# Two transformer layers with attention, gated mixing and feed-forward blocks

A Trainium2 kernel in raw Bass, and a series of changes to it. Each change is traced through the code, then its result is given.

The kernel walks a list of stages; each stage has panels of 512 output columns, and each panel is summed over chunks of four weight tiles. The sync engine loads weight chunks into four `raw` slots, the scalar and vector engines split them into `whi` and `wlo`, and the tensor engine multiplies them with the high and low parts of the activations. Panels alternate between PSUM banks 0 to 3 and 4 to 7: an unpaired panel uses the first two banks of its half, or all four if its kind is in `WIDE`, while a paired panel uses all four and keeps a second partial sum that `cross_out` copies to `full`. The vector engine's `evac` turns the sums into `full` or another buffer such as `h`, from which the scalar, vector and Pool engines produce the next operands. Every engine replays the same panel order with its own `Counts`, and cumulative semaphore counts order them.

## The inputs

The reference program's inputs, by name, type and shape:

~~~text
x: float32 [1, 256, 2048]
positions: int32 [1, 256]
norm_mix: float32 [1, 2048]
norm_mlp: float32 [1, 2048]
final_norm: float32 [2048]
sb_w_qkv: float32 [1, 2048, 6144]
sb_w_o: float32 [1, 2048, 2048]
hg_w_in: float32 [0, 2048, 8192]
hg_lb_logits: float32 [1, 2048]
hg_g_norm: float32 [0, 128]
hg_w_o: float32 [0, 2048, 2048]
mla_w_dkv: float32 [0, 2048, 1344]
mla_q_norm: float32 [0, 768]
mla_kv_norm: float32 [0, 512]
mla_w_uq: float32 [0, 768, 3072]
mla_w_ukv: float32 [0, 512, 4096]
mla_w_o: float32 [0, 2048, 2048]
mlp_w1: float32 [1, 2048, 8192]
mlp_w2: float32 [1, 8192, 2048]
meta_tokens_2: float32 [16, 2048]
norm_mix_g_2: float32 [2048]
w_in_2: float32 [2048, 12288]
b_gate_2: float32 [4096]
pool_w_2: float32 [4, 512, 512]
pool_scale_2: float32 [2048]
conv_w_2: float32 [3, 2048]
conv_out_w_2: float32 [2048, 2048]
w_o_2: float32 [2048, 2048]
norm_ffn_g_2: float32 [2048]
w_gate_up_2: float32 [2048, 11264]
w_down_2: float32 [5632, 2048]
norm_final_g_2: float32 [2048]
~~~

## The kernel

This version passes the check below. Parts that the changes do not touch are left out, as marked.

~~~python
from contextlib import ExitStack
import concourse.bass as bass
from concourse import mybir
ALU = mybir.AluOpType
ACT = mybir.ActivationFunctionType
F32 = mybir.dt.float32
F32R = mybir.dt.float32r
P = 128
D = 2048
NT = D // P
T = 256
MT = T // P
M = 16
TW = M + T
HD = 128
HEADS = D // HD
GH = 4
KT = 4
PW = 512
JT = PW // P
CH = D // (KT * P)
D_FF = 4 * D
FFN = 5632
WINDOWS = (2, 4, 8, 16)
EPS = 1e-6
QK_SCALE = HD ** -0.5
RAW = 4
UK = 2
UNITS = KT // UK
SPLIT = 4
AHEAD = SPLIT
PIECES = NT // UK
X_PARTS = ((0, 1), (1, 2), (2, 3), (3, 4), (4, 6), (6, 8))
KINDS = {
# ... lines 35 to 60 left out
TWO_PARTS = dict(act=1, mid=1)
WIDE = dict([(f"u{g}", (M + 1 - w) // 2 * 2) for g, w in enumerate(WINDOWS)] + [("gc", M - 2), ("vv", M - 2)])
NORM_AT = (2, 3, 5)
NORM_CHUNK = 2
H_TURNS = ((0, 0), (0, 1), (0, 2), (1, 0))
NAMES = ("chunk", "full", "act", "low", "pool", "mid", "sq")
class Panel:
    def __init__(self, kind, weight, row0, col, chunks=CH, tile0=0, src=None, needs=None, pairs=False):
        self.kind, self.weight, self.row0, self.col = kind, weight, row0, col
        self.chunks, self.tile0, self.src, self.needs = chunks, tile0, src, needs
        self.pairs = pairs
    def counts(self):
        more = TWO_PARTS if self.pairs else {}
        return {k: KINDS[self.kind].get(k, 0) + more.get(k, 0) for k in NAMES}
ATTN = Panel("attn", None, 0, None)
class Stage:
    def __init__(self, name, iters, panels, index=None, norm=None, order=None, attn=None):
        self.name, self.iters, self.panels, self.norm = name, iters, panels, norm
        self.order = order or [(k, c) for k, p in enumerate(panels) for c in range(p.chunks)]
        self.attn = attn
        self.index = index or (lambda i, k: i * len(panels) + k)
def attn_steps(st, q):
    if st.attn is None:
        return []
    steps = [(g, st.attn + q - (8 * g + 4)) for g in range(HEADS // GH)]
    return [(g, s) for g, s in steps if 0 <= s <= 8]
def attn_over(st, q):
    return st.attn is None or st.attn + q - (8 * (HEADS // GH - 1) + 4) > 8
class Counts:
    def __init__(self):
        self.n = {k: 0 for k in NAMES}
        self.i, self.per = None, None
    def at(self, name, more=0):
        v = self.n[name] + more
        return v if self.i is None else self.i * self.per[name] + v
# ... lines 96 to 114 left out
def make_stages():
    stages = []
    c = Counts()
    ready = {}
    def add(name, iters, panels, makes=None, norm=None, index=None):
        assert norm is None or iters == 1
        stages.append(Stage(name, iters, panels, index, norm))
        made = []
        for i in range(iters):
            for p in panels:
                c.n["chunk"] += p.chunks
                c.closed(p)
                if makes and p.kind in makes:
                    made.append(c.n["low"])
        ready[name] = made
        return made
    add("q", 1, [Panel("q", "w_qkv", 0, lambda i, g=g: g * PW, src="A", pairs=g >= 1) for g in range(4)], ("q",))
    kv = []
    o_ready = []
    for g in range(4):
        kv.append(Panel("k", "w_qkv", 0, lambda i, g=g: D + g * PW, src="A"))
        kv.append(Panel("v", "w_qkv", 0, lambda i, g=g: 2 * D + g * PW, src="A"))
    stages.append(Stage("kv", 1, kv, attn=0))
    for kind in ("k", "v", "k", "attn", "v", "k", "attn", "v", "k", "attn", "v", "attn"):
        c.event(kind)
        if kind == "attn":
            o_ready.append(c.n["low"])
    c.n["chunk"] += len(kv) * CH
    ready["kv"] = o_ready
    add("w_o", 1, [Panel("res", "w_o1", 0, lambda i, g=g: g * PW, src="B", needs="kv", pairs=g >= 2)
                   for g in range(4)], ("res",))
    stages[-1].order = ([(0, 0), (0, 1), (0, 2), (1, 0), (1, 1), (1, 2), (0, 3), (1, 3)] +
                        [(k, ch) for k in (2, 3) for ch in range(CH)])
    stages[-1].attn = len(kv) * CH
    for f in range(D_FF // D):
        if f == 0:
            add("w1_0", 1, [Panel("relu2", "w1", 0, lambda i, g=g: g * PW, src="C", needs="w_o", pairs=True)
                            for g in range(4)],
                ("relu2",), norm=0)
        else:
            add(f"w1_{f}", 2, [Panel("relu2", "w1", 0, lambda i, f=f, h=h: f * D + i * 2 * PW + h * PW, src="C",
                                     needs="w_o", pairs=True) for h in range(2)], ("relu2",))
        kind = "res2" if f == D_FF // D - 1 else "add"
        add(f"w2_{f}", 2, [Panel(kind, "w2", f * D, lambda i, h=h: i * 2 * PW + h * PW, src="B", needs=f"w1_{f}",
                                            pairs=True) for h in range(2)], (kind,))
    add("u", 1, [Panel(f"u{g}", "w_in", 0, lambda i, g=g: g * PW, src="A", needs="w2_3") for g in range(4)],
        ("u0", "u1", "u2", "u3"), norm=1)
    def loop2(name, kind, weight, col0, src, needs=None, pairs=False, **kw):
        add(name, 2, [Panel(kind, weight, 0, lambda i, h=h: col0 + i * 2 * PW + h * PW, src=src, needs=needs,
                            pairs=pairs) for h in range(2)], (kind,), **kw)
    loop2("ga", "ga", "w_in", 4 * D, "A", pairs=True)
    add("pw", 1, [Panel("pw", "pool_w", g * PW, lambda i: 0, chunks=1, tile0=g * JT, src="B", needs="u",
                         pairs=True)
                  for g in range(4)])
    loop2("gc", "gc", "w_in", 2 * D, "A")
    loop2("vv", "vv", "w_in", 3 * D, "A")
    loop2("gb", "gb", "w_in", 1 * D, "A", pairs=True)
    loop2("gbr", "gbr", "w_in", 5 * D, "A", pairs=True)
    add("co", 1, [Panel("co", "conv_out_w", 0, lambda i, g=g: g * PW, src="B", needs="gb", pairs=True)
                  for g in range(4)], ("co",))
    loop2("wo2", "resb", "w_o2", 0, "C", "co", pairs=True)
    def gate_up(name, d, n, j0=0, norm=None):
        return add(name, n, [Panel("gate", "w_gate_up", 0, lambda i: (d + i) * PW, src="B", needs="wo2", pairs=True),
                             Panel("up", "w_gate_up", 0, lambda i: FFN + (d + i) * PW, src="B", needs="wo2",
# ... lines 179 to 194 left out
def build(nc, x, meta, norm_mix, norm_mlp, final_norm, w_qkv, w_o1, w1, w2, norm_mix_2, w_in, b_gate,
# ... lines 196 to 200 left out
    with ExitStack() as ctx:
        top = [(nc.sbuf_base + 63) // 64 * 64]
        arena_bytes = 0
        def place(name, shape, dt=F32, at=None):
            size = 4
            for s in shape[1:]:
# ... lines 207 to 212 left out
        def sem(name):
            return ctx.enter_context(nc.semaphore(name))
# ... lines 215 to 245 left out
        G, _ = place("G", [P, NT, TW])
# ... lines 247 to 269 left out
        ctx.enter_context(nc.sbuf_tensor("arena", [P, arena_bytes // 4], F32))
        ps = ctx.enter_context(nc.psum_tensor("ps", [P, 8, 512], F32))
        V_MIX, V_MLP, V_FIN1, V_MIX2, V_FFN2, V_PS = (NT * i for i in range(6))
        V_BG, V_CV, V_END = 6 * NT, 8 * NT, 11 * NT
# ... lines 274 to 343 left out
        def cast(ap):
            return ap.bitcast(F32)
        def gain(v0, j):
            return vec[:, bass.ds(v0 + j * JT, JT)].unsqueeze(2).to_broadcast([P, JT, T])
        def rows(r, n):
            return r.unsqueeze(1).to_broadcast([P, JT, n])
        def tiles(buf, j, lo=0, n=T):
            return buf[:, bass.ds(j * JT, JT), lo:lo + n]
        def by_turns(row):
            return row.rearrange("p (a n) -> p n a", a=2)
        def parts_by_turns(rows_):
            return rows_.rearrange("p c (a n) -> p c n a", a=2)
        def in_halves(cols):
            return cols.rearrange("p b (a n) -> p b a n", a=2)
        def narrow(half):
            return ps[:, 4 * half:4 * half + 2, :].rearrange("p b (t n a) -> p (b t) a n", t=2, a=2)
        def token_bank(bank):
            return ps[:, bank, :].rearrange("p (n a) -> p a n", a=2)
        def two_halves(row):
            return row.rearrange("p (a n) -> p a n", a=2)
        def paired(half, part):
            return ps[:, 4 * half:4 * half + 4, part * T:(part + 1) * T]
        def turned(half, part):
            return paired(half, part).rearrange("p b (n a) -> p b a n", a=2)
        def wide(half, lo):
            return ps[:, 4 * half:4 * half + 4, lo:TW].rearrange("p b (n a) -> p b a n", a=2)
        def x_bank(i):
            return ps[:, (2, 3, 6, 7)[i % 4], :].rearrange("p (t n) -> p t n", t=UK)
        def x_part(i):
            return next(n for n, (a, b) in enumerate(X_PARTS) if a <= i < b)
        def x_full_at(i):
            return full[:, UK * (i % 2):UK * (i % 2) + UK, :]
# ... lines 376 to 409 left out
            def body(st, i):
                for k, c in st.order:
                    p = st.panels[k]
                    src = dram[p.weight]
                    n = cnt.n["chunk"]
                    if n < CH and st.iters == 1:
                        if n > 0:
                            load_x(n + 2)
                        load_halves(n)
                        cnt.n["chunk"] += 1
                        continue
                    if n == RAW:
                        load_vectors()
                    if st.iters > 1 or n >= RAW:
                        sp.wait_ge(w_lo, cnt.at("chunk", 1 - RAW) * UNITS)
                    if st.name == "dn_2" and k == 0 and c == 0:
                        sp.dma_start(g_rows[:], norm_final_2.unsqueeze(0).to_broadcast([P, D])).then_inc(g_landed, 16)
                    r = p.row0 + c * KT * P
                    sp.dma_start(raw[:, n % RAW],
                                 src[r:r + KT * P, bass.ds(p.col(i), PW)].rearrange("(t p) n -> p t n", p=P)
                                 ).then_inc(raw_landed[n % RAW], 16)
                    cnt.n["chunk"] += 1
# ... lines 432 to 449 left out
        def unit_of(n, u):
            return (n * UNITS + u) % SPLIT
# ... lines 452 to 459 left out
        def _(act):
# ... lines 461 to 481 left out
            def piece_hi(i):
                act.wait_ge(x_full, i + 1)
                act.activation(a_hi[:, i * UK:(i + 1) * UK, M:TW], x_full_at(i), ACT.Copy).then_inc(x_hi, 1)
            def piece_out(i):
                act.activation(h[:, i * UK:(i + 1) * UK, :], x_bank(i), ACT.Copy).then_inc(x_out, 1)
            def first_panel():
                split_unit(0)
                act.wait_ge(x_full, 1)
                piece_out(0)
                split_unit(1)
# ... lines 492 to 506 left out
                for part in x_landed:
                    act.wait_ge(part, 16)
                act.activation(x_sq[:, m, :], x_tok[:, m, :], ACT.Square,
                               accum_out=stat[:, m:m + 1]).then_inc(ssq_ready, 1)
            def cross_out(p, half):
                if p.pairs:
                    act.wait_ge(w_used, cnt.at("chunk") * UNITS)
                    act.wait_ge(full_ready, cnt.at("full"))
                    act.wait_ge(low_done, cnt.at("low"))
                    if p.kind == "pw":
                        act.wait_ge(act_done, cnt.at("act"))
                    act.activation(in_halves(full[:]), turned(half, 1), ACT.Copy).then_inc(act_done, 1)
            def evac(p, j):
                kind, two = p.kind, int(bool(p.pairs))
                dst = {"q": tiles(b_hi, j), "k": k_hi[:], "v": v_hi[:], "res": tiles(c_hi, j),
                       "res2": tiles(a_hi, j, M), "up": tiles(d_hi, j), "relu2": tiles(b_hi, j), "co": tiles(c_hi, j), "resb": tiles(b_hi, j),
                       "gb": tiles(b_hi, j), "attn": tiles(b_hi, j),
                       "u0": tiles(b_hi, j), "u1": tiles(b_hi, j), "u2": tiles(b_hi, j), "u3": tiles(b_hi, j)}
                if kind == "fin":
                    act.wait_ge(full_ready, cnt.at("full", 1))
                    for m in range(MT):
                        last = act.activation(y_sq[:, m], y_tok[:, m, j * PW:(j + 1) * PW], ACT.Square,
                                              accum_out=sq[:, m, j:j + 1])
                    last.then_inc(act_done, 1)
                    return
                if not KINDS[kind].get("act"):
                    return
                act.wait_ge(full_ready, cnt.at("full", 1))
                if kind == "ga":
                    act.activation(tiles(za, j), full[:], ACT.Sigmoid).then_inc(act_done, 1)
                elif kind == "gbr":
                    act.activation(tiles(G, j), full[:], ACT.Sigmoid).then_inc(act_done, 1)
                elif kind == "gate":
                    act.activation(S1[:, :, 0:T], U[:, :, 0:T], ACT.Sigmoid).then_inc(act_done, 1)
                else:
                    src = full[:].rearrange("p a b -> p (a b)").rearrange("p (a b) -> p a b", b=PW) if kind == "v" else full[:]
                    act.activation(dst[kind], src, ACT.Copy).then_inc(act_done, 1)
                if kind in ("res", "resb", "res2"):
                    act.wait_ge(sq_step, cnt.at("sq"))
                    act.activation(sqt, tiles(h, j), ACT.Square).then_inc(act_done, 1)
                    if kind == "res2":
                        act.activation(U[:, :, 0:T], U[:, :, 0:T], ACT.Square).then_inc(act_done, 1)
            def root(k):
                act.wait_ge(ms_ready, NORM_AT[k])
# ... lines 551 to 576 left out
            def body(st, i):
                for q, (k, c) in enumerate(st.order):
                    p = st.panels[k]
                    first = st.name == "q" and k == 0
                    if not first and not split_early[0]:
                        split_hi()
                    split_early[0] = False
                    cnt.n["chunk"] += 1
                    if st.norm is not None and k == 0 and c == NORM_CHUNK:
                        root(st.norm)
                    if st.name == "dn_2" and k == 3 and c == 0:
                        act.activation(ms[:, 1, 0:2], ms[:, 0, 0:2], ACT.Sqrt)
                    if st.name == "dn_0" and (k, c) in H_TURNS:
                        h_out(H_TURNS.index((k, c)))
                    for g, step in attn_steps(st, q):
                        if step == 7:
                            weights_hi(g)
                    if c == p.chunks - 1:
                        cross_out(p, k % 2)
                        if attn_over(st, q):
                            split_hi()
                            split_early[0] = True
                        evac(p, k // 2 if p.kind in ("k", "v") else st.index(i, k))
                        cnt.closed(p)
                    for g, step in attn_steps(st, q):
                        if step == 2:
                            softplus_ln(g)
                        if step == 4:
                            softplus_hi(g)
                        if step == 6:
                            weights_exp(g)
                        if step == 8:
                            evac(ATTN, g)
                            cnt.event("attn")
            def meta_high():
                act.wait_ge(meta_step, 2)
                act.activation(a_hi[:, :, 0:M], meta_f, ACT.Copy).then_inc(meta_hi, 1)
            run(act, cnt, body, ("w1_3", meta_high))
            for m in range(MT):
# ... lines 616 to 620 left out
                act.activation(tok_root[:, m:m + 1], sq[:, m, 3:4], ACT.Sqrt, bias=tok_ms[:, m:m + 1],
                               scale=1.0 / D).then_inc(y_root, 1)
                act.wait_ge(y_r, m + 1)
                act.wait_ge(pool_done, cnt.at("pool"))
                cols = slice(2 * PW, 3 * PW)
                act.activation(y_tok[:, m, cols], y_tok[:, m, cols], ACT.Copy,
                               scale=tok_r[:, m:m + 1]).then_inc(scaled_act, 1)
                act.wait_ge(scaled_act, m + 1)
                act.dma_start(out[0, m * P:(m + 1) * P, cols], y_tok[:, m, cols]).then_inc(stored, 16)
        @block.vector
        def _(dve):
            cnt = Counts()
            mid = [0]
            def step(ins):
                mid[0] += 1
                ins.then_inc(dve_mid, 1)
                dve.wait_ge(dve_mid, cnt.at("mid", mid[0]))
            def split_lo(ahead=AHEAD // UNITS):
                n = cnt.n["chunk"] + ahead
                if n >= n_chunks:
                    return
                dve.wait_ge(raw_landed[n % RAW], landed_count(cnt, ahead))
                for u in range(UNITS):
                    dve.wait_ge(w_hi, cnt.at("chunk", ahead) * UNITS + (u + 1))
                    s = unit_of(n, u)
                    dve.tensor_tensor(wlo[:, s], raw[:, n % RAW, u * UK:(u + 1) * UK, :], cast(whi[:, s]),
                                      ALU.subtract).then_inc(w_lo, 1)
            dve.memset(ones[:], 1.0).then_inc(consts, 1)
            dve.memset(acc[:], 0.0).then_inc(acc_zero, 1)
            dve.wait_ge(vec_t, 1)
            dve.tensor_copy(vec[:, 0:NT], ps[:, 5, 0:NT]).then_inc(vec_ready, 1)
            dve.wait_ge(vec_ready, 1)
            def piece(i):
                dve.wait_ge(tr_done, i + 1)
                g = vec[:, V_MIX + i * UK:V_MIX + (i + 1) * UK].unsqueeze(2).to_broadcast([P, UK, T])
                if i == 0:
                    dve.tensor_tensor(a_hi[:, 0:UK, M:TW], x_bank(0), g, ALU.mult).then_inc(x_hi, 1)
                dve.tensor_tensor(x_full_at(i), x_bank(i), g, ALU.mult).then_inc(x_full, 1)
                dve.wait_ge(x_full, i + 1)
            def piece_lo(i):
                dve.wait_ge(x_hi, i + 1)
# ... lines 662 to 673 left out
                    piece_lo(i)
                split_unit(PIECES - 1)
                split_unit(PIECES)
                token_rms()
                for i in range(PIECES, PIECES + 3):
                    split_unit(i + 1)
                token_rows()
            def vectors():
                dve.wait_ge(vec_t, 2)
                dve.tensor_copy(vec[:, 0:V_END], ps[:, 3, T:T + V_END]).then_inc(vec_ready, 1)
                dve.wait_ge(vec_ready, 2)
            def token_rms():
                dve.wait_ge(ssq_ready, 2)
                dve.tensor_scalar(stat[:, 2:4], stat[:, 0:2], 1.0 / D, EPS, ALU.mult, ALU.add).then_inc(ms_ready, 1)
                dve.wait_ge(root_ready, 1)
                dve.reciprocal(stat[:, 6:8], stat[:, 4:6]).then_inc(rstd_ready, 1)
                dve.wait_ge(rstd_ready, 1)
                for m in range(MT):
                    last = dve.tensor_scalar(S2[:, m, 0:P], ident[:], stat[:, 6 + m:7 + m], None, ALU.mult)
                last.then_inc(diag_ready, 1)
            def token_rows():
                dve.wait_ge(rr_mm, 1)
                dve.tensor_copy(rr[:, M:TW], ps[:, 3, 0:T]).then_inc(diag_ready, 1)
                dve.wait_ge(diag_ready, 2)
            def meta_operand():
                meta_raw = U[:, 0, 0:NT * M]
                dve.wait_ge(meta_t, 1)
                dve.tensor_copy(meta_raw, ps[:, 2, T:T + NT * M]).then_inc(meta_step, 1)
                dve.wait_ge(meta_step, 1)
                dve.tensor_tensor(meta_f, meta_raw.rearrange("p (t n) -> p t n", n=M),
                                  vec[:, V_MIX2:V_MIX2 + NT].unsqueeze(2).to_broadcast([P, NT, M]),
                                  ALU.mult).then_inc(meta_step, 1)
                dve.wait_ge(meta_step, 2)
                dve.tensor_tensor(U[:, 1, 0:NT * M], meta_raw, meta_raw, ALU.mult).then_inc(meta_step, 1)
                dve.wait_ge(meta_step, 3)
                dve.tensor_reduce(msum, U[:, 1, 0:NT * M].rearrange("p (t n) -> p n t", n=M), mybir.AxisListType.X,
                                  ALU.add).then_inc(meta_step, 1)
            def meta_low():
                dve.wait_ge(meta_hi, 1)
                dve.tensor_tensor(a_lo[:, :, 0:M], meta_f, cast(a_hi[:, :, 0:M]), ALU.subtract).then_inc(meta_step, 1)
            def z_out(g):
                dve.wait_ge(z_ready, g + 1)
                dve.wait_ge(meta_step, 4)
                if g > 0:
                    dve.wait_ge(aw_lo, g)
# ... lines 719 to 738 left out
            def softplus_lo(g):
                dve.wait_ge(sp_hi, g + 1)
                dve.tensor_tensor(p_lo, t2[:], cast(p_hi), ALU.subtract).then_inc(sp_lo, 1)
# ... lines 742 to 744 left out
            def attn_out(g):
# ... lines 746 to 748 left out
                for b, hd in ((2, 0), (6, 2)):
                    dve.tensor_copy(full[:, hd:hd + 2, 0:P], ps[:, b:b + 2, 0:P])
                    last = dve.tensor_copy(full[:, hd:hd + 2, P:T], ps[:, b:b + 2, T:T + P])
                last.then_inc(dve_mid, 1)
                dve.wait_ge(dve_mid, cnt.at("mid", 1))
                for b, hd in ((2, 0), (6, 2)):
                    last = dve.tensor_tensor(full[:, hd:hd + 2, P:T], full[:, hd:hd + 2, P:T], ps[:, b:b + 2, P:T],
# ... lines 756 to 758 left out
                cnt.event("attn")
            def norm(k):
                dve.wait_ge(norm_mm, k + 1)
                dve.tensor_scalar(ms[:, 0, M:TW], ps[:, 7, 0:T], 1.0 / D, EPS, ALU.mult, ALU.add).then_inc(ms_ready, 1)
                dve.wait_ge(root_ready, NORM_AT[k])
                if k != 1:
                    dve.reciprocal(rr[:, M:TW], ms[:, 1, M:TW]).then_inc(rstd_ready, 1)
                else:
                    dve.reciprocal(rr1[:], ms[:, 1, M:TW]).then_inc(norm_mid, 1)
# ... lines 768 to 774 left out
                    dve.wait_ge(root_ready, NORM_AT[k] + 1)
                    dve.reciprocal(rr[:], ms[:, 1, :]).then_inc(norm_mid, 1)
                    dve.wait_ge(norm_mid, 4)
                    dve.tensor_tensor(rr[:, M:TW], rr[:, M:TW], rr1[:], ALU.mult).then_inc(rstd_ready, 1)
                dve.wait_ge(rstd_ready, k + 2)
            def evac(p, half, j):
                kind, two = p.kind, int(bool(p.pairs))
                mid[0] = 0
                dve.wait_ge(w_used, cnt.at("chunk") * UNITS)
                dve.wait_ge(full_ready, cnt.at("full"))
                dve.wait_ge(act_done, cnt.at("act", two))
                dve.wait_ge(pool_done, cnt.at("pool", -KINDS["ga"]["pool"] * (3 - j) if kind == "pw" else 0))
                n, lay = narrow(half), in_halves
                r = rows(rr[:, M:TW], T)
                if p.pairs:
                    step(dve.tensor_tensor(in_halves(full[:]), turned(half, 0), in_halves(full[:]), ALU.add))
                    n, lay = full[:], lambda cols: cols
                if kind == "q":
                    views = [(full[:], n, r)] if p.pairs else [
                        (in_halves(full[:])[:, :, a, :], n[:, :, a, :], in_halves(r)[:, :, a, :]) for a in range(2)]
                    for y, z, scale in views:
                        last = dve.scalar_tensor_tensor(out=y, in0=z, scalar=QK_SCALE, in1=scale,
                                                        op0=ALU.mult, op1=ALU.mult)
                elif kind == "k":
                    last = dve.tensor_tensor(lay(full[:]), n, lay(r), ALU.mult)
                elif kind == "v":
                    for m in range(MT):
                        last = dve.tensor_scalar(full[:].rearrange("p (m t) n -> p m t n", m=MT)[:, m],
                                                 token_bank(4 * half + m), stat[:, 6 + m:7 + m], None, ALU.mult)
                elif kind == "add":
                    last = dve.tensor_tensor(tiles(h, j), tiles(h, j), n, ALU.add)
# ... lines 806 to 863 left out
            def first_sums():
                dve.wait_ge(act_done, cnt.at("act"))
                dve.tensor_reduce(tok_ms, sq[:, :, 0:3], mybir.AxisListType.X, ALU.add).then_inc(y_ms, 1)
                dve.wait_ge(y_ms, 1)
                dve.tensor_scalar(tok_ms, tok_ms, 1.0 / D, EPS, ALU.mult, ALU.add).then_inc(y_ms, 1)
            def last_half(half, m):
# ... lines 870 to 875 left out
                dve.wait_ge(g_landed, 16)
                dve.wait_ge(act_done, cnt.at("act"))
                dve.wait_ge(pool_done, cnt.at("pool"))
                dve.tensor_tensor(y_last[:, m, :], y_tok[:, m, cols], g_rows[:, cols], ALU.mult).then_inc(y_gain, 1)
                dve.wait_ge(y_gain, m + 1)
# ... lines 881 to 887 left out
            def low_part(p, j):
# ... lines 889 to 902 left out
                else:
                    lo, hi = tiles(a_lo, j, M), tiles(a_hi, j, M)
                dve.wait_ge(act_done, cnt.at("act", 1 + int(bool(p.pairs))))
                dve.tensor_tensor(lo, src, cast(hi), ALU.subtract).then_inc(low_done, 1)
            def add_squares(dst, squares, made):
                dve.wait_ge(act_done, cnt.at("act", made))
                dve.tensor_tensor(dst, dst, squares, ALU.add).then_inc(sq_step, 1)
            def after(p, j):
# ... lines 911 to 913 left out
                if kind in ("res", "resb"):
                    dve.wait_ge(tri_ready, 5 if kind == "res" else 7)
                    add_squares(acc[:], sqt, made)
                if kind == "res2":
# ... lines 918 to 920 left out
            folded = [0]
            def fold_sums(k):
                sums = (acc, acc2) if k == 1 else (acc,)
                dve.wait_ge(sq_step, cnt.n["sq"])
                for s in sums:
                    last = dve.tensor_tensor(s[:, 0:2, :], s[:, 0:2, :], s[:, 2:4, :], ALU.add)
                folded[0] += 1
                last.then_inc(sums_step, 1)
                dve.wait_ge(sums_step, folded[0])
                for s in sums:
                    last = dve.tensor_tensor(s[:, 0, :], s[:, 0, :], s[:, 1, :], ALU.add)
                last.then_inc(sums_ready, 1)
            split_early = [False]
            first_panel()
            def body(st, i):
                for q, (k, c) in enumerate(st.order):
                    p = st.panels[k]
                    for g, s in attn_steps(st, q):
                        if s == 5:
                            softplus_lo(g)
                    if st.norm is not None and k == 0 and c == NORM_CHUNK - 1:
                        fold_sums(st.norm)
                    if not (st.name == "q" and k == 0) and not split_early[0]:
                        split_lo()
                    split_early[0] = False
                    cnt.n["chunk"] += 1
                    if st.name == "q" and k == 1 and c == 2:
                        vectors()
                        meta_operand()
                    if st.norm is not None and k == 0 and c == NORM_CHUNK:
                        norm(st.norm)
                    if p.kind == "last" and c == 0:
                        first_sums()
                    if p.kind in ("sum", "fin") and c == p.chunks - 1:
                        row_sum(k % 2, st.index(i, k), k + 1 if st.name == "dn_0" else 4)
                        cnt.closed(p)
                        if p.kind == "sum":
                            split_lo()
                            split_early[0] = True
                    closes = p.kind not in ("sum", "fin", "last") and c == p.chunks - 1
                    if closes:
                        j = k // 2 if p.kind in ("k", "v") else st.index(i, k)
                        evac(p, k % 2, j)
                        if attn_over(st, q):
                            split_lo()
                            split_early[0] = True
                    for g, s in attn_steps(st, q):
                        if s == 1:
                            z_out(g)
                        if s == 3:
                            softplus_sum(g)
                        if s == 7:
                            weights_lo(g)
                    if closes:
                        after(p, j)
                        cnt.closed(p)
                    for g, s in attn_steps(st, q):
                        if s == 8:
                            attn_out(g)
# ... lines 980 to 983 left out
        def _(pool):
            cnt = Counts()
            pool.memset(ident[:], 0.0).then_inc(tri_ready, 1)
            pool.wait_ge(tri_ready, 1)
            pool.affine_select(out=ident[:], in_=ident[:], compare_op=ALU.not_equal, fill=1.0, base=0,
# ... lines 989 to 997 left out
            def conv(j):
                y, t = S1[:, :, 0:T], S2[:, :, 0:T]
                pool.wait_ge(full_ready, cnt.at("full", 1))
                for tap in range(3):
                    dst = y if tap == 0 else t
                    pool.tensor_tensor(dst, U[:, :, M - 2 + tap:TW - 2 + tap], gain(V_CV + tap * NT, j),
                                       ALU.mult).then_inc(pool_done, 1)
                    pool.wait_ge(pool_done, cnt.at("pool", 2 * tap if tap else 1))
                    if tap > 0:
                        pool.tensor_tensor(tiles(G, j) if tap == 2 else y, y, t, ALU.add).then_inc(pool_done, 1)
                        pool.wait_ge(pool_done, cnt.at("pool", 2 * tap + 1))
            def mask(t, before, after, g):
                pool.wait_ge(before, g + 1)
# ... lines 1011 to 1015 left out
            def evac(p, j):
                kind, two = p.kind, int(bool(p.pairs))
                if kind == "ga":
                    pool.wait_ge(rstd_ready, 3)
                    pool.tensor_tensor(tiles(h, j), tiles(h, j), rows(rr1[:], T), ALU.mult).then_inc(pool_done, 1)
                    pool.wait_ge(act_done, cnt.at("act", 1 + two))
                    pool.tensor_tensor(tiles(za, j), tiles(za, j), gain(V_PS, j), ALU.mult).then_inc(pool_done, 1)
                elif kind == "gate":
                    pool.wait_ge(act_done, cnt.at("act", 1 + two))
                    pool.tensor_tensor(S1[:, :, 0:T], S1[:, :, 0:T], U[:, :, 0:T], ALU.mult).then_inc(pool_done, 1)
                elif kind == "fin":
                    cols = slice(j * PW, (j + 1) * PW)
                    pool.wait_ge(g_landed, 16)
                    pool.wait_ge(act_done, cnt.at("act", 1))
                    pool.tensor_tensor(y_tok[:, :, cols], y_tok[:, :, cols],
                                       g_rows[:, cols].unsqueeze(1).to_broadcast([P, MT, PW]),
                                       ALU.mult).then_inc(pool_done, 1)
                elif kind == "vv":
                    conv(j)
            def body(st, i):
                for q, (k, c) in enumerate(st.order):
                    p = st.panels[k]
                    cnt.n["chunk"] += 1
                    if c == p.chunks - 1:
                        evac(p, k // 2 if p.kind in ("k", "v") else st.index(i, k))
                        cnt.closed(p)
                    for g, s in attn_steps(st, q):
                        if s == 4:
                            mask(t2, sp_raw, sp_full, g)
                        if s == 6:
                            mask(t1, a_exp, a_full, g)
                        if s == 8:
                            cnt.event("attn")
# ... lines 1049 to 1066 left out
        def _(pe):
# ... lines 1068 to 1072 left out
            def piece(i):
                pe.wait_ge(x_landed[x_part(i)], 16)
                if i >= 4:
                    pe.wait_ge(x_full, i - 3)
                    pe.wait_ge(x_out, i - 3)
                for t in range(UK):
                    for m in range(MT):
# ... lines 1080 to 1083 left out
            pe.wait_ge(mix_landed, 16)
            pe.transpose(ps[:, 5, 0:NT], gm[:], ident[0:NT, 0:NT]).then_inc(vec_t, 1)
            warm(1)
            piece(0)
            warm(4)
            piece(1)
            def vectors():
                pe.wait_ge(vec_landed, 16 * 8)
                pe.wait_ge(diag_ready, 2)
                for b, v0, v1 in ((0, 0, V_BG), (1, V_BG, V_END)):
                    last = pe.transpose(ps[:, 3, T + v0:T + v1], gv[0:v1 - v0, b, :], ident[0:v1 - v0, 0:v1 - v0])
                last.then_inc(vec_t, 1)
            def meta_turn():
                pe.wait_ge(meta_landed, 16)
                pe.wait_ge(x_out, PIECES)
                for t in range(NT):
                    last = pe.transpose(ps[:, 2, T + t * M:T + (t + 1) * M], meta_tok[:, t * P:(t + 1) * P],
                                        ident[0:M, 0:M])
                last.then_inc(meta_t, 1)
            def token_rows():
                pe.wait_ge(diag_ready, 1)
                for m in range(MT):
                    last = pe.matmul(ps[:, 3, m * P:(m + 1) * P], ones[:], S2[:, m, 0:P], start=(m == 0),
                                     stop=(m == MT - 1), skip_group_check=True)
                last.then_inc(rr_mm, 1)
            bufs = {"A": (a_buf, M), "B": (b_buf, 0), "C": (c_buf, 0), "D": (d_buf, 0)}
            def paired_chunk(p, c, half):
                n = cnt.n["chunk"]
                buf, off = bufs[p.src]
                tok = slice(off, off + T)
                if p.needs:
                    pe.wait_ge(low_done, ready[p.needs][c if p.chunks > 1 else p.tile0 // JT])
                for u in range(UNITS):
                    pe.wait_ge(w_hi, cnt.at("chunk") * UNITS + (u + 1))
                    for kt in range(UK):
                        for j in range(JT):
                            pe.matmul(ps[:, 4 * half + j, :].rearrange("p (c n a) -> p c n a", c=2, a=2),
                                      whi[:, unit_of(n, u), kt, j * P:(j + 1) * P],
                                      parts_by_turns(buf[:, :, p.tile0 + c * KT + u * UK + kt, tok]),
                                      start=c == 0 and u == 0 and kt == 0, stop=False, skip_group_check=True)
                    pe.wait_ge(w_lo, cnt.at("chunk") * UNITS + (u + 1))
                    for kt in range(UK):
                        for j in range(JT):
                            last = pe.matmul(ps[:, 4 * half + j, T:2 * T], wlo[:, unit_of(n, u), kt, j * P:(j + 1) * P],
                                             by_turns(buf[:, 0, p.tile0 + c * KT + u * UK + kt, tok]), start=False,
                                             stop=c == p.chunks - 1 and u == UNITS - 1 and kt == UK - 1,
                                             skip_group_check=True)
                    last.then_inc(w_used, 1)
                cnt.n["chunk"] += 1
            def chunk(p, c, half):
                n = cnt.n["chunk"]
                if p.needs:
                    pe.wait_ge(low_done, ready[p.needs][c if p.chunks > 1 else p.tile0 // JT])
                buf, off = bufs[p.src]
                hi, lo = buf[:, 0], buf[:, 1]
# ... lines 1139 to 1189 left out
                def product(hd, out, w, x, start=False):
                    return pe.matmul(ps[:, hb[hd], out], w, x, start=start, stop=False, skip_group_check=True)
# ... lines 1192 to 1215 left out
            def values(g):
# ... lines 1217 to 1232 left out
                last.then_inc(o_ready, 1)
            def norm(k):
                pe.wait_ge(sums_ready, k + 1)
                last = pe.matmul(ps[:, 7, 0:T], ones[:], acc[:, 0, :], start=True, stop=True, skip_group_check=True)
                if k == 1:
                    pe.wait_ge(meta_step, 5)
                    pe.matmul(ps[:, 6, 0:M], ones[:], msum, start=True, stop=True, skip_group_check=True)
                    last = pe.matmul(ps[:, 6, M:TW], ones[:], acc2[:, 0, :], start=False, stop=True,
# ... lines 1241 to 1252 left out
            def last_chunks(p, half):
                n = cnt.n["chunk"]
                units = [(unit_of(n, u), n * UNITS + u + 1, p.tile0 + KT + u * UK) for u in range(2 * UNITS)]
                for c in (1, 2):
                    pe.wait_ge(low_done, ready[p.needs][c])
                for m in range(MT):
                    tok = slice(m * P, (m + 1) * P)
# ... lines 1260 to 1274 left out
            def banks_free(st, k):
                back = -1
                if st.name == "q" and k < 2:
                    return
                if st.name == "kv" and k >= 2 and k % 2 == 0 or st.name == "w_o" and k == 0:
                    back = -2
                if st.name == "w_o" and k == 1:
                    back = 0
                if st.name == "pw" and k == 1:
                    pe.wait_ge(dve_mid, cnt.at("mid", 1 - KINDS["ga"]["mid"] - 2 * TWO_PARTS["mid"]))
                    return
                pe.wait_ge(full_ready, cnt.at("full", back))
            def body(st, i):
                for q, (k, c) in enumerate(st.order):
                    p = st.panels[k]
                    if p.kind == "last" and c > 0:
                        if c == 1:
                            last_chunks(p, k % 2)
                        continue
                    if c == 0:
                        banks_free(st, k)
                        if st.name == "q" and k == 1:
                            pe.wait_ge(vec_ready, 1)
                            pe.wait_ge(x_out, PIECES)
                            pe.wait_ge(x_full, PIECES)
                        if st.name == "q" and k == 2:
                            pe.wait_ge(vec_ready, 2)
                            pe.wait_ge(meta_step, 1)
                        if st.name == "u" and k == 0:
                            pe.wait_ge(meta_step, 5)
                        if st.norm == 1 and k == 1:
                            pe.wait_ge(norm_mid, 3)
                        elif st.norm is not None and k == 1:
                            pe.wait_ge(ms_ready, NORM_AT[st.norm])
                    if p.pairs:
                        paired_chunk(p, c, k % 2)
                    else:
                        chunk(p, c, k % 2)
                    if st.name == "q" and k == 1 and c == 0:
                        token_rows()
                    if st.name == "q" and k == 1 and c == 1:
                        vectors()
                        meta_turn()
                    if st.name == "dn_0" and (k, c) in H_TURNS:
                        if (k, c) == H_TURNS[0]:
                            gated[0] = cnt.n["full"]
                        turn_h(H_TURNS.index((k, c)))
                    if st.norm is not None and k == 0 and c == NORM_CHUNK:
                        norm(st.norm)
                    if c == p.chunks - 1:
                        cnt.closed(p)
                    for g, s in attn_steps(st, q):
                        if s == 1:
                            scores(g)
                        if s == 6:
                            suffix_sums(g)
                        if s == 8:
                            values(g)
                            cnt.event("attn")
            run(pe, cnt, body)
_INS = ["x", "meta_tokens_2", "norm_mix", "norm_mlp", "final_norm", "sb_w_qkv", "sb_w_o", "mlp_w1", "mlp_w2",
        "norm_mix_g_2", "w_in_2", "b_gate_2", "pool_w_2", "pool_scale_2", "conv_w_2", "conv_out_w_2", "w_o_2",
        "norm_ffn_g_2", "w_gate_up_2", "w_down_2", "norm_final_g_2"]
def kernel(**inputs):
# ... lines 1339 to 1343 left out
    for name in _INS:
        a = np.ascontiguousarray(inputs[name])
        arrays[f"in_{name}_dram"] = a
        args.append(nc.dram_tensor(f"in_{name}_dram", a.shape, mybir.dt.from_np(a.dtype), kind="ExternalInput").ap())
    out = nc.dram_tensor("out_dram", (1, T, D), F32, kind="ExternalOutput").ap()
# ... lines 1349 to 1352 left out
~~~

## The check

Each version is built for the chip and then run in the instruction-level simulator with its race detector on. The run must end, and the outputs must be finite and agree with the reference within bounds. A version can fail by a data race (a PSUM bank conflict among them), a semaphore race, a deadlock, NaN or inf, wrong values, a read of memory that it has not written, or a refusal by the build. The simulator fills memory that was never written with NaN and refuses most reads of bytes that still belong to an earlier tile.

## Change 1, to the kernel above

~~~diff
--- before.py
+++ after.py
@@ -141,8 +141,7 @@
             o_ready.append(c.n["low"])
     c.n["chunk"] += len(kv) * CH
     ready["kv"] = o_ready
-    add("w_o", 1, [Panel("res", "w_o1", 0, lambda i, g=g: g * PW, src="B", needs="kv", pairs=g >= 2)
-                   for g in range(4)], ("res",))
+    add("w_o", 1, [Panel("res", "w_o1", 0, lambda i, g=g: g * PW, src="B", needs="kv") for g in range(4)], ("res",))
     stages[-1].order = ([(0, 0), (0, 1), (0, 2), (1, 0), (1, 1), (1, 2), (0, 3), (1, 3)] +
                         [(k, ch) for k in (2, 3) for ch in range(CH)])
     stages[-1].attn = len(kv) * CH
@@ -163,8 +162,7 @@
         add(name, 2, [Panel(kind, weight, 0, lambda i, h=h: col0 + i * 2 * PW + h * PW, src=src, needs=needs,
                             pairs=pairs) for h in range(2)], (kind,), **kw)
     loop2("ga", "ga", "w_in", 4 * D, "A", pairs=True)
-    add("pw", 1, [Panel("pw", "pool_w", g * PW, lambda i: 0, chunks=1, tile0=g * JT, src="B", needs="u",
-                         pairs=True)
+    add("pw", 1, [Panel("pw", "pool_w", g * PW, lambda i: 0, chunks=1, tile0=g * JT, src="B", needs="u")
                   for g in range(4)])
     loop2("gc", "gc", "w_in", 2 * D, "A")
     loop2("vv", "vv", "w_in", 3 * D, "A")
@@ -513,8 +511,6 @@
                     act.wait_ge(w_used, cnt.at("chunk") * UNITS)
                     act.wait_ge(full_ready, cnt.at("full"))
                     act.wait_ge(low_done, cnt.at("low"))
-                    if p.kind == "pw":
-                        act.wait_ge(act_done, cnt.at("act"))
                     act.activation(in_halves(full[:]), turned(half, 1), ACT.Copy).then_inc(act_done, 1)
             def evac(p, j):
                 kind, two = p.kind, int(bool(p.pairs))
@@ -680,7 +676,7 @@
                 token_rows()
             def vectors():
                 dve.wait_ge(vec_t, 2)
-                dve.tensor_copy(vec[:, 0:V_END], ps[:, 3, T:T + V_END]).then_inc(vec_ready, 1)
+                dve.tensor_copy(vec[:, 0:V_END], ps[:, 7, T:T + V_END]).then_inc(vec_ready, 1)
                 dve.wait_ge(vec_ready, 2)
             def token_rms():
                 dve.wait_ge(ssq_ready, 2)
@@ -693,12 +689,12 @@
                 last.then_inc(diag_ready, 1)
             def token_rows():
                 dve.wait_ge(rr_mm, 1)
-                dve.tensor_copy(rr[:, M:TW], ps[:, 3, 0:T]).then_inc(diag_ready, 1)
+                dve.tensor_copy(rr[:, M:TW], ps[:, 7, 0:T]).then_inc(diag_ready, 1)
                 dve.wait_ge(diag_ready, 2)
             def meta_operand():
                 meta_raw = U[:, 0, 0:NT * M]
                 dve.wait_ge(meta_t, 1)
-                dve.tensor_copy(meta_raw, ps[:, 2, T:T + NT * M]).then_inc(meta_step, 1)
+                dve.tensor_copy(meta_raw, ps[:, 6, T:T + NT * M]).then_inc(meta_step, 1)
                 dve.wait_ge(meta_step, 1)
                 dve.tensor_tensor(meta_f, meta_raw.rearrange("p (t n) -> p t n", n=M),
                                   vec[:, V_MIX2:V_MIX2 + NT].unsqueeze(2).to_broadcast([P, NT, M]),
@@ -783,7 +779,7 @@
                 dve.wait_ge(w_used, cnt.at("chunk") * UNITS)
                 dve.wait_ge(full_ready, cnt.at("full"))
                 dve.wait_ge(act_done, cnt.at("act", two))
-                dve.wait_ge(pool_done, cnt.at("pool", -KINDS["ga"]["pool"] * (3 - j) if kind == "pw" else 0))
+                dve.wait_ge(pool_done, cnt.at("pool"))
                 n, lay = narrow(half), in_halves
                 r = rows(rr[:, M:TW], T)
                 if p.pairs:
@@ -1097,13 +1093,13 @@
                 pe.wait_ge(meta_landed, 16)
                 pe.wait_ge(x_out, PIECES)
                 for t in range(NT):
-                    last = pe.transpose(ps[:, 2, T + t * M:T + (t + 1) * M], meta_tok[:, t * P:(t + 1) * P],
+                    last = pe.transpose(ps[:, 6, T + t * M:T + (t + 1) * M], meta_tok[:, t * P:(t + 1) * P],
                                         ident[0:M, 0:M])
                 last.then_inc(meta_t, 1)
             def token_rows():
                 pe.wait_ge(diag_ready, 1)
                 for m in range(MT):
-                    last = pe.matmul(ps[:, 3, m * P:(m + 1) * P], ones[:], S2[:, m, 0:P], start=(m == 0),
+                    last = pe.matmul(ps[:, 7, m * P:(m + 1) * P], ones[:], S2[:, m, 0:P], start=(m == 0),
                                      stop=(m == MT - 1), skip_group_check=True)
                 last.then_inc(rr_mm, 1)
             bufs = {"A": (a_buf, M), "B": (b_buf, 0), "C": (c_buf, 0), "D": (d_buf, 0)}
~~~

The change makes the `w_o` and `pw` panels unpaired, drops one `pw` wait in `cross_out`, widens a `pool_done` wait, and renumbers PSUM banks 2 and 3 to 6 and 7 in several setup transfers. Two things are to be checked: whether the vector engine's `vectors` reads the bank that the tensor engine's `vectors` writes, and whether banks 6 and 7 hold no live `paired_chunk` sums when `token_rows` and `meta_turn` write them.

On the vector engine `vectors` now copies `ps[:, 7, T:T + V_END]`, while the tensor engine's `vectors` still transposes into `ps[:, 3, T + v0:T + v1]`. `vec` would be loaded from a bank those transposes never write. That copy runs at k=1, c=2, behind the fault below.

The `q` panels keep `pairs=g >= 1`, so panel 1 accumulates in `ps[:, 4 * half + j, :]`, banks 4 to 7, over four chunks. `token_rows` runs after chunk 0 of that panel and writes bank 7 over its live sums. The tensor engine then enters chunk 1 and writes bank 7 again at j=3. Its waits there are `w_hi` and `w_lo` for units 10 and 11, and the vector engine issues `split_unit` up to 11 before `token_rows()`. The wait for `diag_ready` 2 comes only after chunk 1.

The vector engine's read of `ps[:, 7, 0:T]` waits for `rr_mm` alone. Chunk 1's matmuls and this read therefore use bank 7 unordered, which the Trainium skill's PSUM page describes as a collision.

Verdict: it fails with a data race.

Result: the version failed with a data race.

~~~text
PsumBankConflict: PSUM bank conflict (core 0): DVE READ(ps) and the earlier PE WRITE(ps) both use PSUM bank 7, partitions 0-31, and nothing orders them: the earlier instruction is PE instruction #285 and engine DVE is only synchronized with PE instructions through #269. Two engines may not access one 2048-byte PSUM bank within the same 32-partition quadrant at the same time, reads included and whether or not their bytes overlap (here partitions 0-127 on PE and 0-127 on DVE): the bank is one single-ported RAM per partition and the hardware does not arbitrate. On trn2 the NEFF runs to completion and NRT reports TRAINIUM_NC_ERROR_TYPE_PSUM_COLLISION (NRT_EXEC_COMPLETED_WITH_ERR, code 1004), a colliding read can return corrupted data and a colliding Activation or DVE write is mostly dropped; measured for every pairing of a PE write, an Activation read or write and a DVE read or write in one block, clean across quadrants and across banks. Order the two with a semaphore wait, or put them on different banks. (neuron-cc's scheduler fences such pairs, in a pass concourse does not run; Tile serializes the accesses to each PSUM bank.)
[cut]
~~~

## Change 2, to the kernel above

~~~diff
--- before.py
+++ after.py
@@ -513,8 +513,6 @@
                     act.wait_ge(w_used, cnt.at("chunk") * UNITS)
                     act.wait_ge(full_ready, cnt.at("full"))
                     act.wait_ge(low_done, cnt.at("low"))
-                    if p.kind == "pw":
-                        act.wait_ge(act_done, cnt.at("act"))
                     act.activation(in_halves(full[:]), turned(half, 1), ACT.Copy).then_inc(act_done, 1)
             def evac(p, j):
                 kind, two = p.kind, int(bool(p.pairs))
~~~

The change removes the wait on `act_done` that `cross_out` made for `pw` panels before writing `full`. Two things are to be checked: whether the last `ga` panel's Sigmoid has finished reading `full` before the first `pw` panel's `cross_out` overwrites it, and whether the waits on `w_used`, `full_ready` and `low_done` order each later `pw` write of `full` after the previous panel's uses.

The `ga` branch of the scalar engine's `evac` runs `act.activation(tiles(za, j), full[:], ACT.Sigmoid)` once `full_ready` reaches `cnt.at("full", 1)`, and counts it in `act_done`. The body calls `cross_out`, `split_hi`, then `evac`. The next chunk is `pw` panel 0, which has one chunk, and `split_early` skips its `split_hi`, so the Copy into `in_halves(full[:])` directly follows the Sigmoid.

Of the three waits left, `w_used` counts matmul units, which for `pw` need the `u` results but nothing of `za`. `full_ready` had its value before the Sigmoid began. `low_done` counts low parts, and `dst` has no `ga` entry, so no high part exists to subtract. None covers the Sigmoid's read. The Trainium skill's ScalarE page has back-to-back ACTIVATEs overlapping by about 93 ns, so queue order is not completion.

For later panels, `evac` has no `pw` branch and `dst` no `pw` entry, so the scalar engine leaves no further read of `full` open. The first `pw` Copy writes `full` unordered with the last `ga` Sigmoid's read.

Verdict: it fails with a data race.

Result: the version failed with a data race.

~~~text
RaceCondition: Single-core race (core 0)
WRITE(full_57) without proper synchronization with prior op READ(full_57) which is Activation instruction #602, but this WRITE is only synchronized with Activation instructions through #599.
Prior Instruction I-3955 : ACT Activation out=[dt.float32@za_71_set:R[Activation_tmp_3953][[4096, 128], [1, 1024]]] in=[dt.float32@full_57_set:[[1024, 128], [1, 1024]], 0, 1, 0] func=ActivationFunctionType.Sigmoid  update:S[act_done]++1
Current Instruction I-3961 : ACT Activation wait:S[low_done]>=44 out=[dt.float32@full_57_set:[[1024, 128], [1, 1024]]] in=[dt.float32@ps_set+256:[[4096, 128], [512, 4], [1, 2], [2, 128]], 0, 1, 0] func=ActivationFunctionType.Copy  update:S[act_done]++1
~~~

## Change 3, to the kernel above

~~~diff
--- before.py
+++ after.py
@@ -783,7 +783,7 @@
                 dve.wait_ge(w_used, cnt.at("chunk") * UNITS)
                 dve.wait_ge(full_ready, cnt.at("full"))
                 dve.wait_ge(act_done, cnt.at("act", two))
-                dve.wait_ge(pool_done, cnt.at("pool", -KINDS["ga"]["pool"] * (3 - j) if kind == "pw" else 0))
+                dve.wait_ge(pool_done, cnt.at("pool"))
                 n, lay = narrow(half), in_halves
                 r = rows(rr[:, M:TW], T)
                 if p.pairs:
~~~

The change makes the vector engine's `evac` wait, for `pw` panels as for the others, for the whole `pool_done` count so far instead of a count that depends on `j`. Two things are to be checked: whether the Pool engine can reach that count without anything the vector engine does after the wait, and whether the count covers the Pool's last write of the `za` tiles of panel `j`.

Each of the four `ga` panels makes two `pool_done` increments on Pool, one with the `h` product and one with the `za` product, so the stage adds 8; Pool's `evac` has no `pw` branch. Pool waits for `rstd_ready` 3, which `norm(1)` on the vector engine waits for itself in stage `u`, and for `act_done` at `cnt.at("act", 1 + two)`, the Sigmoid of the same panel. That Sigmoid needs the `full_ready` of the vector engine's `ga` evac, which stands earlier in its program. The line above the changed one, `dve.wait_ge(act_done, cnt.at("act", two))`, already covers all four Sigmoids. Pool has only its own queued products left, so nothing behind the new wait feeds it.

Tile j of `za` gets its last Pool write from the product with `gain(V_PS, j)`, increment 2 * (j + 1) of the stage. For j = 0 to 3 this is 2, 4, 6 and 8. The old expression subtracted 2 * (3 - j) and asked for exactly these; the new one asks for 8 each time, which includes every one of them.

Verdict: it passes the check.

Result: the version passed the check.

## Change 4, to the kernel above

~~~diff
--- before.py
+++ after.py
@@ -128,7 +128,7 @@
                     made.append(c.n["low"])
         ready[name] = made
         return made
-    add("q", 1, [Panel("q", "w_qkv", 0, lambda i, g=g: g * PW, src="A", pairs=g >= 1) for g in range(4)], ("q",))
+    add("q", 1, [Panel("q", "w_qkv", 0, lambda i, g=g: g * PW, src="A") for g in range(4)], ("q",))
     kv = []
     o_ready = []
     for g in range(4):
~~~

The change makes all four `q` panels unpaired, where only the first was before. Two things are to be checked: whether the banks that `chunk` writes and `narrow` reads for these panels stay apart from the columns of banks 2 and 3 used by `token_rows`, `vectors` and `meta_turn`, and whether the `act_done` and `dve_mid` counts still match the increments made once `cross_out` skips these panels.

An unpaired `q` panel goes through `chunk`, and `evac` reads it as `narrow(half)`, that is `ps[:, 4 * half:4 * half + 2, :]`. Panels 0 to 3 alternate halves and occupy banks 0–1, 4–5, 0–1 and 4–5. `token_rows` and `vectors` fill columns 0 to 255 and 256 to 431 of bank 3, `meta_turn` fills columns 256 to 511 of bank 2, and the vector engine's copies name the same banks. Panel 1 still waits for `x_out` and `x_full` to reach 8 before these transfers overwrite the x banks. The `q` sums never share a bank with these transfers.

`Panel.counts` adds `TWO_PARTS`, one `act` and one `mid`, only under `self.pairs`. The increments hang on the same flag: `cross_out` raises `act_done` inside `if p.pairs:`, and `evac` calls `step` inside its own `if p.pairs:`. The waits use `two`, now 0, or `1 + int(bool(p.pairs))`, now 1. For three panels the expected and the made counts each fall by one per semaphore.

The `q` branch then takes its two-view list, whose two values of `a` cover both column halves of `full`.

Verdict: it passes the check.

Result: the version passed the check.

## Change 5, to the kernel above

~~~diff
--- before.py
+++ after.py
@@ -141,8 +141,7 @@
             o_ready.append(c.n["low"])
     c.n["chunk"] += len(kv) * CH
     ready["kv"] = o_ready
-    add("w_o", 1, [Panel("res", "w_o1", 0, lambda i, g=g: g * PW, src="B", needs="kv", pairs=g >= 2)
-                   for g in range(4)], ("res",))
+    add("w_o", 1, [Panel("res", "w_o1", 0, lambda i, g=g: g * PW, src="B", needs="kv") for g in range(4)], ("res",))
     stages[-1].order = ([(0, 0), (0, 1), (0, 2), (1, 0), (1, 1), (1, 2), (0, 3), (1, 3)] +
                         [(k, ch) for k in (2, 3) for ch in range(CH)])
     stages[-1].attn = len(kv) * CH
@@ -163,8 +162,7 @@
         add(name, 2, [Panel(kind, weight, 0, lambda i, h=h: col0 + i * 2 * PW + h * PW, src=src, needs=needs,
                             pairs=pairs) for h in range(2)], (kind,), **kw)
     loop2("ga", "ga", "w_in", 4 * D, "A", pairs=True)
-    add("pw", 1, [Panel("pw", "pool_w", g * PW, lambda i: 0, chunks=1, tile0=g * JT, src="B", needs="u",
-                         pairs=True)
+    add("pw", 1, [Panel("pw", "pool_w", g * PW, lambda i: 0, chunks=1, tile0=g * JT, src="B", needs="u")
                   for g in range(4)])
     loop2("gc", "gc", "w_in", 2 * D, "A")
     loop2("vv", "vv", "w_in", 3 * D, "A")
@@ -944,6 +942,8 @@
                         split_lo()
                     split_early[0] = False
                     cnt.n["chunk"] += 1
+                    if st.norm is not None and k == 0 and c == NORM_CHUNK - 1:
+                        fold_sums(st.norm)
                     if st.name == "q" and k == 1 and c == 2:
                         vectors()
                         meta_operand()
@@ -1091,19 +1091,19 @@
                 pe.wait_ge(vec_landed, 16 * 8)
                 pe.wait_ge(diag_ready, 2)
                 for b, v0, v1 in ((0, 0, V_BG), (1, V_BG, V_END)):
-                    last = pe.transpose(ps[:, 3, T + v0:T + v1], gv[0:v1 - v0, b, :], ident[0:v1 - v0, 0:v1 - v0])
+                    last = pe.transpose(ps[:, 7, T + v0:T + v1], gv[0:v1 - v0, b, :], ident[0:v1 - v0, 0:v1 - v0])
                 last.then_inc(vec_t, 1)
             def meta_turn():
                 pe.wait_ge(meta_landed, 16)
                 pe.wait_ge(x_out, PIECES)
                 for t in range(NT):
-                    last = pe.transpose(ps[:, 2, T + t * M:T + (t + 1) * M], meta_tok[:, t * P:(t + 1) * P],
+                    last = pe.transpose(ps[:, 6, T + t * M:T + (t + 1) * M], meta_tok[:, t * P:(t + 1) * P],
                                         ident[0:M, 0:M])
                 last.then_inc(meta_t, 1)
             def token_rows():
                 pe.wait_ge(diag_ready, 1)
                 for m in range(MT):
-                    last = pe.matmul(ps[:, 3, m * P:(m + 1) * P], ones[:], S2[:, m, 0:P], start=(m == 0),
+                    last = pe.matmul(ps[:, 7, m * P:(m + 1) * P], ones[:], S2[:, m, 0:P], start=(m == 0),
                                      stop=(m == MT - 1), skip_group_check=True)
                 last.then_inc(rr_mm, 1)
             bufs = {"A": (a_buf, M), "B": (b_buf, 0), "C": (c_buf, 0), "D": (d_buf, 0)}
~~~

The change makes the `w_o` and `pw` panels unpaired, adds a `fold_sums` call after the chunk count, and has the tensor engine write its setup results to banks 6 and 7. Two things are to be checked: whether the vector engine reads the banks that `token_rows`, `vectors` and `meta_turn` now write, and whether `fold_sums` folds `acc` and raises `sums_ready` exactly once per norm.

The tensor engine now writes bank 7 in `token_rows` and `vectors` and bank 6 in `meta_turn`. The vector engine still copies from `ps[:, 3, 0:T]`, `ps[:, 3, T:T + V_END]` and `ps[:, 2, T:T + NT * M]`, where old `x_bank` data lies. This second fault corrupts values, and the comparison of outputs would show it, after the run.

`fold_sums` is called before `split_lo()` as printed and again after `cnt.n["chunk"] += 1`, both at k=0, c=1. In `w1_0` the first call ends by writing `acc[:, 0, :]` and raising `sums_ready`. The second waits for `sq_step`, already met, and reads `acc[:, 0:2, :]`. Between them `split_lo` waits only for `raw_landed` and `w_hi`. No vector-engine wait covers the write, so the read of `acc` races with it.

By the Trainium skill's VectorE page an intervening DVE op removes a stale read, and `split_lo` puts two there. A chip can still go wrong: rows 1 and 2 are added once more, row 3 twice more, and `sums_ready` rises by two per norm.

Verdict: it fails with a data race.

Result: the version failed with a data race.

~~~text
RaceCondition: Single-core race (core 0)
READ(acc_61) without proper synchronization with prior op WRITE(acc_61) which is DVE instruction #286, but this READ is only synchronized with DVE instructions through #285.
Prior Instruction I-6381 : DVE TensorTensor wait:S[sums_step]>=1 out=[dt.float32@acc_61_set:[[1024, 128], [1, 256]]] in=[dt.float32@acc_61_set:[[1024, 128], [1, 256]], dt.float32@acc_61_set+256:[[1024, 128], [1, 256]]] op=AluOpType.add  update:S[sums_ready]++1
Current Instruction I-6388 : DVE TensorTensor wait:S[sq_step]>=4 out=[dt.float32@acc_61_set:[[1024, 128], [1, 512]]] in=[dt.float32@acc_61_set:[[1024, 128], [1, 512]], dt.float32@acc_61_set+512:[[1024, 128], [1, 512]]] op=AluOpType.add  update:S[sums_step]++1
~~~
